# A change to a kernel

A Trainium2 kernel in raw Bass. Each change is traced through the code before it is run; then its result is given, and at the end why.

## The inputs

From the reference program:

~~~python
D_MODEL = 1024
BATCH = 1
SEQ = 256
DEPTH = 2
GRID_W = 64
CTX_LEN = 256
HEAD_DIM = 64
ROPE_THETA = 10000.0
Q_BLOCK = 128
MLA_HEADS = 8
MLA_Q_RANK = 256
MLA_KV_RANK = 128
MLA_NOPE = 64
MLA_ROPE = 32
MLA_V = 64
SWA_HEADS = 8
SWA_KV_HEADS = 2
SWA_GROUP = SWA_HEADS // SWA_KV_HEADS
WINDOW = 128
DIFF_HEADS = D_MODEL // (2 * HEAD_DIM)
D_FF = 2816
ALPHA = (2 * DEPTH) ** 0.25
BETA = (8 * DEPTH) ** -0.25
LN_EPS = 1e-5
RMS_EPS = 1e-6
NEG_INF = -1e30
N_EVEN = (DEPTH + 1) // 2
N_ODD = DEPTH // 2
EVEN_Q_SIZES = (MLA_Q_RANK, SWA_HEADS * HEAD_DIM)
EVEN_KV_SIZES = (MLA_KV_RANK, MLA_ROPE, SWA_KV_HEADS * HEAD_DIM, SWA_KV_HEADS * HEAD_DIM)
EVEN_Q_COLS = sum(EVEN_Q_SIZES)
EVEN_IN = EVEN_Q_COLS + sum(EVEN_KV_SIZES)
EVEN_OUT = MLA_HEADS * MLA_V + SWA_HEADS * HEAD_DIM
DIFF_QK_COLS = DIFF_HEADS * 2 * HEAD_DIM
ODD_IN = 3 * DIFF_QK_COLS
ODD_OUT = DIFF_HEADS * 2 * HEAD_DIM
DEPTH_2 = 1
D_MIX = 2 * D_MODEL
D_SSD = D_MIX // 2
D_SC = D_MIX - D_SSD
CHUNK = 128
def setup_inputs(seed=0):
    out = dict(first_inputs(seed))
    for name, value in second_inputs(seed + 1).items():
        if name != "x":
            out[name + "_2"] = value
    return out
def setup_inputs(seed=0):
    import zlib
    import numpy as np
    out = dict(_drawn_inputs(seed))
    spreads = {}
    factors = {'b_mod': 4.126,
     'ffn_conv_b': 6.977,
     'mla_q_norm': 8.0,
     'mla_w_qb': 3.184,
     'mla_kv_norm': 8.0,
     'swa_sink': 8.0,
     'diff_lam_q1': 3.116,
     'diff_lam_k2': 5.614,
     'diff_subln_g': 35.689,
     'sc_norm_2': 3.288,
     'norm_ffn_2': 2.896,
     'router_group_b_2': 33.216,
     'router_expert_b_2': 3.875,
     'norm_final_2': 22.785}
    for name, (base, spread) in spreads.items():
        noise = np.random.default_rng([zlib.crc32(name.encode()), seed]).standard_normal(out[name].shape)
        drawn = base * np.exp(spread * noise) if base else spread * noise
        out[name] = __import__('jax').numpy.asarray(drawn.astype(out[name].dtype))
    for name, factor in factors.items():
        out[name] = (out[name] * factor).astype(out[name].dtype)
    return out
~~~

## The kernel

This version passes the check below. Parts that the changes do not touch are left out, as marked.

~~~python
import math
from contextlib import ExitStack, nullcontext
import numpy as np
import concourse.bass as bass
from concourse import mybir
F32 = mybir.dt.float32
F32R = mybir.dt.float32r
ALU = mybir.AluOpType
ACT = mybir.ActivationFunctionType
AX = mybir.AxisListType
D = 1024
F = 2816
NF = F // 128
S = 256
NT = 272
# ... lines 16 to 22 left out
SLOT = 2048
SPLITS = 3
ARENA = 16800
# ... lines 26 to 28 left out
AHEAD = 8704
SPARE = 14848
U_AT = 9 * SLOT
LOW_AT = 9 * SLOT + 16 * NT
YC_AT = U_AT + 16 * NT + 256
HALF = NF // 2
# ... lines 35 to 38 left out
    at, n = {}, 0
# ... lines 40 to 48 left out
        at[name] = (n, cols)
# ... lines 50 to 52 left out
    at, n = {}, 0
# ... lines 54 to 59 left out
        at[name] = (n, cols)
# ... lines 61 to 81 left out
def consts():
    at, n = const_layout()
# ... lines 84 to 97 left out
    put("maskb", np.where(i[None, :] >= i[:, None], 0, NEG).astype(np.float32))
    c64, s64 = rope_table(64)
    put("cos128", np.concatenate([c64, c64]))
    s64 = s64 * rope_signs(64)
    put("sin128", np.concatenate([s64, s64]))
    c32, s32 = rope_table(32)
    put("cos96", np.concatenate([np.ones((64, S), np.float32), c32]))
    put("sin96", np.concatenate([np.zeros((64, S), np.float32), s32 * rope_signs(32)]))
    put("ties", np.tile(ties().reshape(1, 32), (128, 1)))
    strip = np.zeros((128, 46), np.float32)
    strip[:64, 14] = strip[64:, 15] = 1 / 64
    put("strip", strip)
    strip = np.zeros((128, 35), np.float32)
    strip[:, 3] = 1 / 256
    put("strip4", strip)
    put("slot", np.tile((32 * np.argsort(TILES)[i // 32] + i % 32 + 1).astype(np.float32), (128, 1)))
    put("eps5", np.full((128, 1), 1e-5, np.float32))
# ... lines 115 to 123 stand in the diff
            return g, c - first, steps
RAW = ("qb", "kvb", "mod", "modc", "eg", "eu", "ed")
FIRST_TILES = ((0, 128, "kept.qa", 0), (128, 128, "kept.qa", 1), (256, 128, "kept.kv"), (320, 96, "kept.kr"),
               (416, 128, "kept.ks"), (544, 128, "kept.vs"))
FIRST = 672
def chunk_plan():
    p = []
    for i in range(4):
        if i == 0:
            p += [(("abk", 0), 2 * FIRST)]
        p += [(("modc", 2 * i), 2048), (("modc", 2 * i + 1), 2048)]
        if i < 3:
            p += [(("abk", i + 1), 2 * FIRST)]
    p += [(("abq", i), 2048) for i in range(2)]
    p += [(("mod", 0, i), 2048) for i in range(8, 12)]
    p += [(("kvb", 0), 768)]
    for half in range(2):
        p += [(("qb", half), 768)] + [(("kvb", 1), 256)] * half
    p += [(("mod", 0, i), 2048) for i in range(12, 24)]
    p += [(("about", i), 2048) for i in range(4)]
    p += ffn_plan(0)
# ... lines 145 to 151 stand in the diff
    for e in range(NP + 1):
        if e < NP:
            p += [(("eg", x, i), 2048) for i in range(2) for x in (e, partner(e))]
        down = [(("ed", x, i), 2048) for i in range(2) for x in (e - 1, partner(e - 1))] if e else []
        up = [(("eu", x, i), 2048) for i in range(2) for x in (e, partner(e))] if e < NP else []
        p += up + down if e == NP - 1 else down + up
    return p
def partner(p):
    return 4 * (3 - p // 4) + p % 4
def ffn_plan(l):
    p = []
    for half in range(2):
        for i in range(HALF):
            f = HALF * half + i
            p.append((("gu", l, f), 2048))
            if l == 0 and f == 1:
                p += [(("mod", 1, c), 2048) for c in MODS_FIRST[1:]]
            if l == 0 and f == 0:
                p.append((("mod", 1, MODS_FIRST[0]), 2048))
            if l == 1 and f == 0:
                p += [(("mod", 1, c), 2048) for c in MODS_LATE]
            if l == 0 and f in MOD_AT:
                p.append((("mod", 1, MOD_AT[f]), 2048))
# ... lines 175 to 184 left out
def host_chunk(x, key):
    kind = key[0]
    if kind == "mod":
# ... lines 188 to 212 left out
    if kind == "gu":
# ... lines 214 to 219 left out
    if kind == "din":
        return pack_k(x["diff_w_in"][0][:, 256 * key[1]:256 * key[1] + 256])
    if kind == "dout":
# ... lines 223 to 252 left out
    at, n = vec_layout()
# ... lines 254 to 296 left out
    def at(self, name, *key):
        if not self.final:
            return None, 1
        return self.final[name.split(".")[0]], self.value[(name,) + key]
# ... lines 301 to 322 left out
def build(nc, wts, xin, meta, vecs, conds, csts, gains, out):
# ... lines 324 to 326 left out
    index = {key: n for n, (key, _) in enumerate(plan)}
    with ExitStack() as ctx:
        sb = lambda name, shape: ctx.enter_context(nc.sbuf_tensor(name, shape, F32))
# ... lines 330 to 342 left out
        deep = nc.alloc_sbuf_tensor_at("deep", [128, deep_size], F32, offset=base)
        UHL = nc.alloc_sbuf_tensor_at("UHL", [128, 16 * NT], F32R, offset=base + 4 * U_AT)
# ... lines 345 to 347 left out
        arena = sb("arena", [128, ARENA])
        PARTS = nc.alloc_sbuf_tensor_at("parts", [128, 2 * HALF * 512], F32R, offset=base)
        ahead = nc.alloc_sbuf_tensor_at("ahead", [128, 2 * SLOT], F32, offset=base + 4 * AHEAD)
# ... lines 351 to 374 left out
        up, at = marks.up, marks.at
# ... lines 376 to 388 left out
        top = [0]
        def area(*shape):
            n = int(np.prod(shape))
            a = arena[:, top[0]:top[0] + n]
            top[0] += n
            assert top[0] <= ARENA, top[0]
            if len(shape) == 1:
                return a
            if len(shape) == 2:
                return a.rearrange("p (a b) -> p a b", a=shape[0])
            return a.rearrange("p (a b c) -> p a b c", a=shape[0], b=shape[1])
        def parts(n, width):
            h = lambda t: t[:, 0:n * width].rearrange("p (a b) -> p a b", a=n)
            return h(HH), h(HL)
        def at_k(p, k, *cols):
            return tuple(t[(slice(None), k) + (cols or (slice(None),))] for t in p)
# ... lines 405 to 412 stand in the diff
        spare_at = {SLOTS: 2048, SLOTS + 1: 4096, SLOTS + 2: 6144, SLOTS + 3: 8192, SLOTS + 4: 0}
        whole = [key[0] in RAW for key, _ in plan]
        turn, chunk_of_turn = [], []
        for n in range(len(plan)):
            turn.append(len(chunk_of_turn))
            if not whole[n]:
                chunk_of_turn.append(n)
        def landed(n):
            return s_w[slot_of[n]], 16 * slot_of[:n + 1].count(slot_of[n])
        def raw(n):
            s = slot_of[n]
            if n in beside:
                place, a = beside[n]
                return place[:, a:a + plan[n][1]]
            if s < SLOTS:
                return ring[:, s * SLOT:s * SLOT + plan[n][1]]
            return arena[:, spare_at[s]:spare_at[s] + plan[n][1]]
# ... lines 430 to 433 left out
        def act_high(e, n, ahead=3):
            for i in range(high_at[0], min(n + ahead, len(plan))):
                high_at[0] = i + 1
                if whole[i]:
                    continue
                e.wait_ge(*landed(i))
                if turn[i] >= SPLITS:
                    e.wait_ge(*at("used", chunk_of_turn[turn[i] - SPLITS]))
                e.activation(split_parts(i)[0], raw(i), ACT.Copy).then_inc(*up("high", i))
        def dve_low(e, n, ahead=2):
            short = plan[n][0][:2] == ("gu", 0) and plan[n][0][2] and n + 1 < len(plan) and plan[n + 1][0][0] == "mod"
            for i in range(low_at[0], min(n + (3 if short else ahead), len(plan))):
                low_at[0] = i + 1
                if whole[i]:
                    continue
                hi, lo = split_parts(i)
                e.wait_ge(*at("high", i))
                e.tensor_tensor(lo, raw(i), hi.bitcast(F32), ALU.subtract).then_inc(*up("low", i))
# ... lines 452 to 471 left out
                    t.then_inc(*(up("used", n) if m else up("tile", *name)))
# ... lines 473 to 489 left out
                        t.then_inc(*(up("used", cs[0]) if m else up("tile", *names[0])))
# ... lines 491 to 497 left out
                t.then_inc(*(up("used", cs[1]) if m else up("tile", *names[1])))
        pe_rows, act_rows, dve_rows = [], [None], []
        def pe_mod(e, l, c):
            g, k, steps = mod_step(l, c)
            n = index["mod", l, c]
            w = weights(e, n)
            b = banks.of["mod", l, g] if k else bank(e, "mod", l, g)
            for j in range(4):
                o = 2 * k if steps == 8 else 4 * k + 2 * (j // 2)
                t = e.matmul(ps[32 * j:32 * j + 32, b, :], scond[:, o:o + 32], w[:, 512 * j:512 * j + 512], start=k == 0,
                             stop=k == steps - 1)
            t.then_inc(*up("used", n))
            pe_mod_end(e)
            if k == steps - 1:
                banks.give(b, "mrow", l, g)
                pe_rows.append((l, g))
        def pe_mod_end(e):
            if pe_rows:
                l, g = pe_rows.pop()
                b = bank(e, "modT", l, g)
                e.wait_ge(*at("mrow", l, g))
                for m in range(4):
                    t = e.matmul(ps[:, b, 8 * m:8 * m + 8], mrow[:, 128 * m:128 * m + 128], cond[:, 16:24], start=True,
                                 stop=True)
                t.then_inc(*up("modT", l, g))
                banks.give(b, "mod_ready.sum", l, g)
        def act_mod(e, l, c):
            g, k, steps = mod_step(l, c)
            n = index["mod", l, c]
            act_high(e, n)
            if k == steps - 1:
                e.wait_ge(*at("used", n))
                if act_rows[0]:
                    e.wait_ge(*at("modT", *act_rows[0]))
                e.activation(mrow[:, :], B("mod", l, g), ACT.Copy).then_inc(*up("mrow", l, g))
                act_rows[0] = (l, g)
        def dve_mod(e, l, c):
            g, k, steps = mod_step(l, c)
            dve_low(e, index["mod", l, c])
            dve_mod_end(e)
            if k == steps - 1:
                dve_rows.append((l, g))
        def dve_mod_end(e):
            if dve_rows:
                l, g = dve_rows.pop()
                e.wait_ge(*at("modT", l, g))
                if l and g > 1:
                    o = modv[l][:, 8 * g + 16:8 * g + 24, :]
                    to = o.rearrange("p (j m) s -> p j m s", j=2)
                    turned = B("modT", l, g)[:, 0:32].rearrange("p (m j s) -> p j m s", m=4, j=4)
                    bm = cond[:, 88 + 8 * g:96 + 8 * g].rearrange("p (j m) -> p j m", j=2)
                    e.tensor_tensor(to, turned[:, 0:2], bm.unsqueeze(3).to_broadcast([128, 2, 4, 2]),
                                    ALU.add).then_inc(*up("mod_ready.half", l, g))
                    e.wait_ge(*at("mod_ready.half", l, g))
                    e.tensor_tensor(to, to, turned[:, 2:4], ALU.add).then_inc(*up("mod_ready.sum", l, g))
                    if g == 2:
                        e.wait_ge(*at("mod_ready.sum", l, g))
                        e.tensor_scalar(o, o, 1.0, None, ALU.add).then_inc(*up("mod_ready.one", l, g))
                    return
                bm = cond[:, 24 + 48 * l + 16 * g:40 + 48 * l + 16 * g].rearrange("p (j m) -> p j m", j=4)
                e.tensor_tensor(modv[l][:, 16 * g:16 * g + 16, :].rearrange("p (j m) s -> p j m s", j=4),
                                B("modT", l, g)[:, 0:32].rearrange("p (m j s) -> p j m s", m=4, j=4),
                                bm.unsqueeze(3).to_broadcast([128, 4, 4, 2]), ALU.add).then_inc(*up("mod_ready.sum", l, g))
                if g != 1:
                    o = modv[l][:, 8 if g == 0 else 32:16 if g == 0 else 40, :]
                    e.wait_ge(*at("mod_ready.sum", l, g))
                    e.tensor_scalar(o, o, 1.0, None, ALU.add).then_inc(*up("mod_ready.one", l, g))
# ... lines 565 to 597 left out
        def dve_fold(e, tag, l, sc, sh, gname, bname, lg):
            e.wait_ge(*modulation(l, sc // 8))
            e.wait_ge(*modulation(l, sh // 8))
            for s in range(2):
                e.tensor_tensor(fold[:, s, :], V(f"{gname}{lg}", 0, 8), modv[l][:, sc:sc + 8, s], ALU.mult)
                e.tensor_tensor(fold[:, 4 + s, :], V(f"{bname}{lg}", 0, 8), modv[l][:, sc:sc + 8, s],
                                ALU.mult).then_inc(*up("fold.shift", tag, s))
                e.wait_ge(*at("fold.shift", tag, s))
                e.tensor_tensor(fold[:, 2 + s, :], fold[:, 4 + s, :], modv[l][:, sh:sh + 8, s], ALU.add)
            e.tensor_scalar(lnc[:, 0, :], V(f"{gname}{lg}", 0, 8), ALPHA, None, ALU.mult)
            e.tensor_scalar(lnc[:, 1, :], V(f"{bname}{lg}", 0, 8), ALPHA, None, ALU.mult).then_inc(*up("fold", tag))
# ... lines 609 to 649 left out
        def pe_norm(e, N, between=(), warm=None):
# ... lines 651 to 654 left out
            for c in between[:1]:
                pe_mod(e, 1, c)
# ... lines 657 to 663 left out
            for c in between[1:]:
                pe_mod(e, 1, c)
# ... lines 666 to 687 left out
        def act_norm(e, N, y, full=True):
# ... lines 689 to 691 left out
            if tag in ROOT_FIRST:
                c = index[("dout", 3) if tag == "n10" else ("down", 1, 1, 7)]
                act_high(e, c, next_pair(c))
# ... lines 695 to 718 left out
        def dve_norm(e, N, y, full=True):
# ... lines 720 to 738 left out
            if tag == "n01":
                e.wait_ge(*at("used", index["mod", 1, MODS_LAST[0]]))
# ... lines 741 to 745 left out
                    center(j + 2)
                return
            H = parts(8, n)
            for j in range(9):
                if j < 8:
                    e.wait_ge(*at("scaled.centered", tag, j))
                    e.tensor_tensor(N.T8[:, j, :], y[:, j, :], unit, ALU.mult).then_inc(*up("scaled", tag, j))
                    center(j + 2)
                if j:
                    i = j - 1
                    e.wait_ge(*at("norm_high", tag, i))
                    e.tensor_tensor(H[1][:, i, :], N.HB[:, i % 3, :], H[0][:, i, :].bitcast(F32),
                                    ALU.subtract).then_inc(*up("norm_low", tag, i))
        def pe_out_pair(e, key, src, arrive, n, tag):
            c = index[key + (0,)]
            bs = [bank(e, "out", key, m) for m in range(2)]
# ... lines 762 to 767 stand in the diff
                pe_out_pair(e, key, src, arrive, n, tag)
            for i in range(1 if pair else 0, 8 // mt_per):
                c = index[key + (i,)]
                w = weights(e, c)
                width = plan[c][1] // nk
                for m in range(mt_per):
                    j = i * mt_per + m
                    b = bank(e, "out", key, j)
                    for k in range(nk):
                        if j == 0:
                            e.wait_ge(*at(*arrive(k)))
                        t = mm3(e, ps[:, b, 0:n], w, slice(width * k + 128 * m, width * k + 128 * m + 128),
                                at_k(src, k, slice(0, n)), k, nk)
                    t.then_inc(*(up("used", c) if m == mt_per - 1 else up("tile", *key, j)))
                    banks.give(b, "y", key if not mean else tag, j)
                    if N:
                        pe_out_sums(e, N, j, 1 if pair else 0)
            if N:
                for c in between:
                    pe_mod(e, 1, c)
                pe_seven_moments(e, N)
                pe_last_moments(e, N)
        def pe_out_sums(e, N, j, late):
            if j == 1 + late:
                pe_shift_sums(e, N)
            elif j == 2 + late:
                pe_shift(e, N)
        def next_pair(c):
            return [n for n in range(c + 1, len(plan)) if not whole[n]][1] + 1 - c
        def act_out_sums(e, N, j):
            if j == 0:
                act_shift(e, N)
            elif j == 2:
                for i in range(3):
                    act_squares(e, N, i)
            elif j > 2:
                act_squares(e, N, j)
        def act_out(e, key, mt_per, tag=None):
# ... lines 806 to 817 stand in the diff
            added = 1
# ... lines 819 to 825 stand in the diff
                    added = i * mt_per - 1
                if tag in NORMS and i == 8 // mt_per - 1:
                    for d in range(added, i * mt_per):
                        dve_add_moments(e, NORMS[tag], d)
                    added = i * mt_per
                dve_low(e, c, next_pair(c) if i in PAIR_AHEAD.get(tag, ()) else 2)
                for m in range(mt_per):
                    j = i * mt_per + m
                    if tag in NORMS and j == 7:
                        for d in range(added, 7):
                            dve_add_moments(e, NORMS[tag], d)
                    e.wait_ge(*(at("used", c) if m == mt_per - 1 else at("tile", *key, j)))
                    if j == 0:
                        e.wait_ge(*modulation(l, gt // 8))
                    if nxt:
                        e.wait_ge(*at(*nxt, j))
                    if j > 2 and tag in NORMS:
                        e.wait_ge(*at("center", tag, j))
                    for s, a, z in halves(n):
                        t = e.scalar_tensor_tensor(out=X[:, j, a:z], in0=B("out", key, j)[:, a:z],
# ... lines 846 to 851 stand in the diff
            h2 = lambda a: PARTS[:, a * HALF * 512:a * HALF * 512 + HALF * n].rearrange("p (a b) -> p a b", a=HALF)
            return h2(0), h2(1)
        class Ffn:
            def __init__(self, l, n, arrive, tag):
                area(2 * HALF * 512)
                self.l, self.n, self.arrive, self.tag = l, n, arrive, tag
                self.T, self.SG = area(3, n), area(3, n)
        def pe_ffn(e, F_):
            l, n = F_.l, F_.n
            H = parts(8, n)
            for half in range(2):
                if half == 0:
                    bs = [(bank(e, "gate", l, f), bank(e, "up", l, f)) for f in range(2)]
                    if l:
                        pe_warm(e, bs[0][0], 2, split_parts(index["gu", l, 0])[0])
                    four_tiles(e, [index["gu", l, f] for f in range(2)], [[ps[:, b, 0:n] for b in bf] for bf in bs], H,
                               [("gu", l, f) for f in range(2)], ("norm_low", F_.arrive), ("norm_high", F_.arrive))
                for i in range(HALF):
# ... lines 870 to 872 left out
                    else:
                        c = index["gu", l, f]
                        w = weights(e, c)
                        bg, bu = bank(e, "gate", l, f), bank(e, "up", l, f)
                        two_tiles(e, c, w, (ps[:, bg, 0:n], ps[:, bu, 0:n]), H, ("gu", l, f), False)
                    banks.give(bg, "conv", l, f, 1)
                    banks.give(bu, "gated", l, f)
                    if l == 0 and f in MOD_AT:
                        pe_mod(e, 1, MOD_AT[f])
                pe_mod_end(e)
                pe_out(e, ("down", l, half), HALF, ffn_parts(n), lambda k: ("part_low", l, HALF * half + k), n, 1, l, F_.tag,
                       half == 1)
        def through(l, f):
            return index["gu", l, f + 2] + 1 - index["gu", l, f]
        def act_ffn(e, F_, put_off):
            l, n = F_.l, F_.n
            H2 = ffn_parts(n)
            for half in range(2):
                for i in range(HALF):
                    f = HALF * half + i
                    z = f % 3
                    c = index["gu", l, f]
                    if l == 0 or i == 0:
                        act_high(e, c, through(l, f) if f < 2 else 3)
                    e.wait_ge(*at("tile", "gu", l, f))
# ... lines 898 to 905 left out
                    if l:
                        act_high(e, c, 4 if f else index["gu", 1, 3] + 1 - c)
# ... lines 908 to 913 left out
                    if l == 0 and f in MOD_AT:
                        act_mod(e, 1, MOD_AT[f])
                act_out(e, ("down", l, half), 1, F_.tag if half else None)
        def dve_ffn(e, F_, gt_from, fold_next=None):
# ... lines 918 to 920 left out
            for half in range(2):
                for i in range(HALF):
                    f = HALF * half + i
                    z = f % 3
                    c = index["gu", l, f]
                    g3 = B("gate", l, f)[:, 0:n].rearrange("p (s t) -> p s t", s=nh)
                    t3 = F_.T[:, z, :].rearrange("p (s t) -> p s t", s=nh)
                    if l == 0 or i == 0:
                        dve_low(e, c, through(l, f) if f < 2 else 2)
# ... lines 930 to 935 left out
                    if l and i < HALF - 1:
                        dve_low(e, c, 3)
# ... lines 938 to 941 left out
                    if l and f == 0:
                        dve_low(e, c, index["gu", 1, 3] + 1 - c)
# ... lines 944 to 946 left out
                    if l and i == HALF - 1:
                        dve_low(e, c, 3)
                    if l == 0 and f in MOD_AT:
                        dve_mod(e, 1, MOD_AT[f])
                dve_mod_end(e)
                if half and fold_next:
                    dve_fold(e, *fold_next)
# ... lines 954 to 1005 left out
        N10 = Norm("n10", 256)
# ... lines 1007 to 1009 left out
        F1 = Ffn(1, 256, "n10", "n11")
# ... lines 1011 to 1013 left out
        ROOT_FIRST = ("n10", "n11")
        PAIR_AHEAD = {"n00": (2, 3), "n01": (6, 7), "n10": (2,), "n11": (6,)}
        def pe_inputs(e):
# ... lines 1017 to 1023 left out
            for k in range(8):
# ... lines 1025 to 1029 left out
                for x, (c0, m, *name) in enumerate(FIRST_TILES):
# ... lines 1031 to 1038 left out
            for x, (_, _, *name) in enumerate(FIRST_TILES):
                banks.give(bs[x], *name)
            c = [index["abq", i] for i in range(2)]
            pe_mod(e, 0, 8)
# ... lines 1043 to 1047 left out
            pe_mod(e, 0, 9)
# ... lines 1049 to 1055 left out
            pe_mod(e, 0, 10)
            pe_tiles(e, c[1], ((0, 128, "kept.qs", 2),), False)
            pe_mod(e, 0, 11)
            pe_mod_end(e)
# ... lines 1060 to 1063 left out
        def pe_tiles(e, c, tiles, ends=True, n=512, halfway=None):
            w = weights(e, c)
            width = plan[c][1] // 8
            for x, (c0, m, *name) in enumerate(tiles):
# ... lines 1068 to 1072 left out
                t.then_inc(*(up("used", c) if ends and x == len(tiles) - 1 else up("tile", *name)))
# ... lines 1074 to 1077 left out
        def pe_rms(e, name, squares, ones):
            b = bank(e, "sums", name)
            for m, x in enumerate(squares):
# ... lines 1081 to 1107 left out
        def act_inputs(e):
            e.wait_ge(*COND)
            e.activation(scond[:, :], cond[:, 0:46], ACT.Silu).then_inc(*up("cond"))
            act_high(e, index["abk", 0], 1)
            act_block_mod(e, 0)
            for j in range(8):
# ... lines 1114 to 1116 left out
                if j % 2 == 0 and j < 6:
                    act_high(e, index["abk", j // 2 + 1], 1)
                if j == 6:
                    act_high(e, index["abq", 0], 1)
            done = [at("used", index["abk", 3]) if name[0] == "kept.vs" else at("tile", *name) for _, _, *name in FIRST_TILES]
# ... lines 1122 to 1131 left out
            act_high(e, c[1], 1)
# ... lines 1133 to 1143 left out
            for i in range(8, 12):
                act_mod(e, 0, i)
# ... lines 1146 to 1159 left out
        def dve_inputs(e):
            dve_low(e, index["abk", 0], 1)
            for j in range(8):
                dve_first_block(e, j)
                if j % 2 and j < 7:
                    dve_low(e, index["abk", j // 2 + 1], 1)
            c = [index["abq", i] for i in range(2)]
            dve_low(e, c[0], 1)
            dve_low(e, c[1], 1)
# ... lines 1169 to 1177 left out
            for i in range(8, 12):
                dve_mod(e, 0, i)
            dve_mod_end(e)
# ... lines 1181 to 1215 left out
        def pe_heads(e):
# ... lines 1217 to 1222 left out
            for i in range(len(UNITS) + 3):
# ... lines 1224 to 1229 left out
                if i in MODS_AT:
                    pe_mod(e, 0, MODS_AT[i])
                for j in turned_at(i):
                    pe_turn(e, j)
            pe_mod_end(e)
        def act_heads(e):
# ... lines 1236 to 1238 left out
            act_high(e, index["qb", 0])
            act_high(e, index["qb", 1])
            act_high(e, index["kvb", 1])
            for i in range(len(UNITS) + 4):
# ... lines 1243 to 1254 left out
                if i in MODS_AT:
                    act_mod(e, 0, MODS_AT[i])
        def dve_heads(e):
            for h in range(2):
                dve_queries(e, h)
            dve_low(e, index["qb", 1])
            for i in range(len(UNITS) + 4):
# ... lines 1262 to 1274 left out
                if i in MODS_AT:
                    dve_mod(e, 0, MODS_AT[i])
# ... lines 1277 to 1280 left out
            dve_low(e, index["kvb", 1])
            dve_mod_end(e)
# ... lines 1283 to 1306 left out
        def pe_scores(e, j):
# ... lines 1308 to 1317 left out
            for q in range(query_tiles(j)):
                q0 = 128 * qt if lat else 256 + 128 * q
                for s, h in enumerate(heads(UNITS[j])):
# ... lines 1321 to 1398 left out
        def pe_values(e, j):
# ... lines 1400 to 1405 left out
            for kt in range(nk):
                vt = kt if lat else kt + 2
                for s, h in enumerate(heads(UNITS[j])):
# ... lines 1409 to 1447 left out
        def pe_diff_inputs(e):
            b = [[bank(e, "kept.kd", 2 * i + m) for m in range(2)] for i in range(2)]
            four_tiles(e, [index["din", 4 + i] for i in range(2)], [[ps[:, x, :] for x in bi] for bi in b], HP,
# ... lines 1451 to 1453 left out
            pe_mod_end(e)
            for i in range(2, 4):
                c = index["din", 4 + i]
# ... lines 1457 to 1459 left out
            for i in range(4):
                n = index["din", 8 + i]
# ... lines 1462 to 1472 left out
                    t.then_inc(*(up("used", n) if c else up("tile", "vd", i)))
                    banks.give(b, "vd", i, c)
            for i in range(4):
                c = index["din", i]
# ... lines 1477 to 1483 left out
        def act_diff_inputs(e):
            put_off = [lambda j=j: act_residual(e, N01, X, j, 256) for j in range(8)]
            act_high(e, index["din", 4])
            for i in range(4):
                c = index["din", 4 + i]
                if i != 1:
                    act_high(e, c)
# ... lines 1491 to 1494 left out
                    act_keep(e, Kd[:, h, :], 128, ("kept.kd", h), at("used", c) if m else at("tile", "kept.kd", h))
            for go in put_off:
                go()
            for i in range(4):
                n = index["din", 8 + i]
                act_high(e, n)
                for c in range(0, 4, 2):
                    e.wait_ge(*(at("used", n) if c else at("tile", "vd", i)))
                    e.activation(Vd[:, c:c + 2, 256 * i:256 * i + 256], B("vd", i, c).rearrange("p (c n) -> p c n", c=2),
                                 ACT.Copy).then_inc(*up("vd", i, c))
            for i in range(4):
                c = index["din", i]
                act_high(e, c)
                for m in range(2):
                    h = 2 * i + m
                    act_keep(e, Qd[:, h, :], 128, ("kept.qd", h), at("used", c) if m else at("tile", "kept.qd", h), 256)
# ... lines 1511 to 1517 left out
            act_high(e, index["dout", 0], 2)
        def dve_diff_inputs(e):
            rope = lambda name, t, h: dve_rope(e, (name, h), t[:, h, :], 128, "cos128", "sin128", TMPD)
            dve_low(e, index["din", 4])
            for i in range(2, 4):
                dve_low(e, index["din", 4 + i])
# ... lines 1524 to 1526 left out
            for i in range(4):
                dve_low(e, index["din", 8 + i])
            for i in range(4):
                dve_low(e, index["din", i], 1 if i == 3 else 2)
# ... lines 1531 to 1545 left out
            lv = V("lam", 0, 256)
            for a in range(2):
                q, k = lv[:, 128 * a:128 * a + 64], lv[:, 128 * a + 64:128 * a + 128]
                t = e.tensor_tensor_reduce(out=SQ1[:, 64 * a:64 * a + 64], in0=q, in1=k, scale=1.0, scalar=0.0, op0=ALU.mult,
                                           op1=ALU.add, accum_out=lm[:, a:a + 1])
            t.then_inc(*up("lam.sums"))
        def dve_lam(e):
            e.wait_ge(*at("lam_exp"))
            e.tensor_tensor(lm[:, 4:5], lm[:, 3:4], lm[:, 2:3], ALU.subtract).then_inc(*up("lam.gap"))
            e.wait_ge(*at("lam.gap"))
            e.tensor_scalar(lm[:, 5:6], lm[:, 4:5], -LAM_INIT, None, ALU.add).then_inc(*up("lam"))
        HEADS = (range(6), range(6, 8))
        def pe_diff(e):
            pe_diff_values(e, 0)
            for i in range(3, 8):
                pe_diff_scores(e, i)
                if i > 3:
# ... lines 1563 to 1577 stand in the diff
            for h in HEADS[part]:
                b = bank(e, "spread", h)
                for qt in range(2):
                    t = e.matmul(ps[:, b, 128 * qt:128 * qt + 128], weight[:, qt, h:h + 1].to_broadcast([128, 128]),
                                 ident, start=True, stop=True)
                t.then_inc(*up("spread", h))
                banks.give(b, "od_unit", h)
        def act_diff(e):
            act_diff_turn(e, 1)
            act_diff_scores(e, 3)
            act_diff_values(e, 0)
            for i in range(4, 7):
                act_diff_scores(e, i)
                act_diff_turn(e, i - 2)
                act_diff_values(e, i - 3)
            act_diff_scores(e, 7, (0,))
            act_diff_turn(e, 5)
# ... lines 1595 to 1607 left out
        def act_diff_turn(e, j):
            if j >= 2:
                e.wait_ge(*at("diff_values", j - 2))
# ... lines 1611 to 1632 left out
        def dve_diff(e):
            e.tensor_scalar(sg, V("subln"), 1.0 - LAM_INIT, None, ALU.mult).then_inc(*up("diff_weighed.gain"))
            for i in range(3, 11):
# ... lines 1636 to 1639 left out
                elif i == 8:
                    dve_low(e, index["dout", 0], 1)
                e.wait_ge(*at("diff_values", i - 3))
                e.tensor_copy(Qd[:, i - 3, :], B("od", i - 3)[:, 0:256]).then_inc(*up("od", i - 3))
                if i == 9:
                    dve_head_limit(e, 0)
                    dve_head_weight(e, 0)
                    dve_low(e, index["dout", 1], 1)
# ... lines 1648 to 1660 left out
        def pe_diff_scores(e, j):
            e.wait_ge(*at("rope", "kept.qd", j))
            for qt in range(2):
                for a in range(2):
                    b = bank(e, "diff_scores", j, 2 * qt + a)
                    e.matmul(ps[:, b, :], Qd[64 * a:64 * a + 64, j, 128 * qt:128 * qt + 128], Kd[64 * a:64 * a + 64, j, :],
                             start=True, stop=True).then_inc(*up("diff_scores", j, 2 * qt + a))
                    banks.give(b, "diff_exp", j, 2 * qt + a)
        def dve_diff_scores(e, j):
            c0 = 4 * (j % 3)
            for i in range(4):
                e.wait_ge(*at("diff_scores", j, i))
                e.tensor_reduce(mx[:, c0 + i:c0 + i + 1], B("diff_scores", j, i), AX.X,
# ... lines 1674 to 1676 left out
        def act_diff_scores(e, j, qts=(0, 1)):
            c0, z = 4 * (j % 3), j % 3
            e.wait_ge(*at("diff_max.shift", j))
            for qt in qts:
                for a in range(2):
# ... lines 1682 to 1684 left out
                    e.activation(P3[z][:, qt, :] if a else PAD[:, z, qt, :], B("diff_scores", j, i), ACT.Exp,
# ... lines 1686 to 1710 left out
        def pe_diff_values(e, h):
# ... lines 1712 to 1716 left out
            t.then_inc(*up("diff_values", h))
# ... lines 1718 to 1816 left out
            t.then_inc(*(up("used", c) if m else up("tile", *name)))
        def win_done(f):
            c = index["win", f // 2]
            return at("used", c) if f % 2 else at("tile", "win", f)
# ... lines 1821 to 1846 left out
        def act_win(e):
# ... lines 1848 to 1862 left out
            for i in range(12):
                act_high(e, index["win", i])
# ... lines 1865 to 1893 left out
        def dve_win_tile(e, f):
# ... lines 1895 to 1900 left out
            for i, a in enumerate((2, 1, 0)):
# ... lines 1902 to 1907 left out
        def dve_win(e):
# ... lines 1909 to 1913 left out
            for i in range(12):
                dve_low(e, index["win", i])
# ... lines 1916 to 2227 left out
        def act_second_half(e):
            act_high(e, index["win", 12])
            act_win_tiles(e, (22, 23))
            for i in range(12):
# ... lines 2232 to 2237 left out
                if i < 11:
                    act_high(e, index["win", 13 + i])
# ... lines 2240 to 2242 left out
        def dve_second_half(e):
            dve_low(e, index["win", 12])
            dve_win_tile(e, 22)
            dve_win_tile(e, 23)
            for i in range(12):
# ... lines 2248 to 2251 left out
                if i < 11:
                    dve_low(e, index["win", 13 + i])
                if i:
                    dve_scan(e, 2 * i)
                if i == 10:
                    dve_low(e, index["wout", 1, 0])
            dve_scan(e, 23)
        def act_last_tiles(e):
# ... lines 2260 to 2262 left out
            act_high(e, index["wout", 1, 0])
            act_sc_norm(e, 6, 7)
        def dve_last_tiles(e):
# ... lines 2266 to 2269 left out
            dve_low(e, index["wout", 1, 1])
# ... lines 2271 to 2279 left out
                    t.then_inc(*(up("used", c) if m else up("tile", "wout", half, i)))
# ... lines 2281 to 2373 left out
        def act_wout(e):
            act_last_tiles(e)
            for i in range(3):
                act_high(e, (index["wout", 1, 1], index["wout", 1, 2], index["wout", 1, 3])[i])
# ... lines 2378 to 2380 left out
            for i in range(4):
                act_high(e, index["wout", 0, i])
# ... lines 2383 to 2385 left out
        def dve_wout(e):
# ... lines 2387 to 2389 left out
            for half in (1, 0):
                for i in range(4):
# ... lines 2392 to 2395 left out
                    else:
                        dve_low(e, c + 1 if half and i > 1 else c)
                    for m in range(2):
                        j = 2 * i + m
                        e.wait_ge(*(at("used", c) if m else at("tile", "wout", half, i)))
                        e.tensor_tensor(R[:, j, LATENT], R[:, j, LATENT], B("wout", half, j)[:, 0:NL],
                                        ALU.add).then_inc(*up("mixed", half, j))
                    if half and i == 0:
                        dve_low(e, index["wout", 1, 2])
# ... lines 2405 to 2421 left out
        XG = arena[:, AHEAD + 2048:AHEAD + 6144].rearrange("p (z k s) -> p z k s", z=2, k=8)
        junk = arena[:, 4096:6144].rearrange("p (c f) -> p c f", c=2)
        last_junk = arena[:, 2048:4096].rearrange("p (c f) -> p c f", c=2)
# ... lines 2425 to 2429 left out
        beats, beaten = arena[:, 5120:5280].rearrange("p (c r a b) -> p c r a b", c=2, r=5, a=4), area(2, 5, 4)
# ... lines 2431 to 2441 left out
        LAST_OUT = arena[:, 0:2048].rearrange("p (c f) -> p c f", c=2)
        OTHER = deep[:, 10 * SLOT:11 * SLOT], other_b[:, :]
        SGE = deep[:, 11 * SLOT:11 * SLOT + 512]
        assert 11 * SLOT + 512 <= YC_AT
        over_g = deep[:, 2 * SLOT:2 * SLOT + 4 * NL].rearrange("p (a b) -> p a b", a=4)
        over_c = deep[:, 2 * SLOT + 4 * NL:2 * SLOT + 5 * NL]
        over_t = deep[:, 3 * SLOT:4 * SLOT].rearrange("p (c f) -> p c f", c=2)
        over_u = deep[:, 4 * SLOT:5 * SLOT].rearrange("p (k t) -> p k t", k=8)
# ... lines 2450 to 2456 left out
        def dve_route(e):
# ... lines 2458 to 2472 left out
            e.tensor_tensor(beats, rows.unsqueeze(3).to_broadcast(whole), rows.unsqueeze(4).to_broadcast(whole),
                            ALU.subtract).then_inc(*up("route", "ahead"))
            e.wait_ge(*at("route", "ahead"))
# ... lines 2476 to 2487 left out
        def dve_places(e):
# ... lines 2489 to 2493 left out
            e.tensor_scalar(more[:, 0:8], b[:, 32:40], 32.0, 1.0, ALU.is_gt, ALU.add).then_inc(*up("route", "places"))
            e.tensor_scalar(sides[:, 0:NP], b[:, 32:40], 32.0, float(SLOT), ALU.is_le, ALU.mult)
            e.wait_ge(*at("route", "places"))
# ... lines 2497 to 2571 left out
        def pe_gather(e, q):
# ... lines 2573 to 2576 left out
            if q == 0:
# ... lines 2578 to 2583 left out
                for b, j in zip(bs, range(2)):
# ... lines 2585 to 2661 left out
        PLACES = ((deep, YC_AT),) + tuple((deep, 2 * SLOT * i) for i in range(5)) + ((under_x, 0),)
        def chunk_step(kind, p, i):
            return (index[kind, p, i] - first_expert) // 2
        def chunk_place(q):
            return PLACES[(q - 1) % DOUBLES] if q else (ahead, 0)
# ... lines 2667 to 2901 left out
        def pe_over(e):
# ... lines 2903 to 2914 left out
            for x in range(NE):
# ... lines 2916 to 2924 left out
                for y, kind in enumerate(("eg", "eu")):
                    e.wait_ge(s_over, 32 * (3 * x + y + 1))
                    for m in range(4):
                        b = over_bank(e, kind, x, m)
                        for k in range(8):
                            t = e.matmul(ps[:, b, 0:NL], deep[:, 512 * k + 128 * m:512 * k + 128 * m + 128], over_u[:, k, :],
# ... lines 2931 to 2934 left out
                for j in range(4):
                    n, c = divmod(j, 2)
                    b = over_bank(e, "ed", x, j)
                    for k in range(4):
# ... lines 2939 to 2941 left out
                        t = e.matmul(ps[:, b, :], over_g[:, k, 128 * c:128 * c + 128], deep[:, a:a + 512], start=k == 0, stop=k == 3)
# ... lines 2943 to 2986 left out
        def sp_over(e):
            for x in range(NE):
                for y, kind in enumerate(("eg", "eu", "ed")):
# ... lines 2990 to 2995 left out
                    for i in range(2):
                        m = index[kind, x, i]
                        side = (m - first_expert) % 2
                        e.dma_start(deep[:, i * SLOT:i * SLOT + SLOT],
# ... lines 3000 to 3033 left out
        def tensor_program(e):
# ... lines 3035 to 3037 left out
            pe_norm(e, N00, MODS_FIRST)
            pe_ffn(e, F0)
            pe_norm(e, N01, MODS_LAST)
            pe_diff_inputs(e)
            pe_diff(e)
            pe_out(e, ("dout",), 8, OD, "od_low", 256, 2, 1, "n10", pair=True,
                   between=MODS_LATE[:1])
            pe_norm(e, N10, MODS_LATE[1:])
            pe_ffn(e, F1)
            pe_norm(e, N11, (), index["win", 0])
            pe_win(e)
            pe_second_half(e)
            pe_wout(e)
            pe_routing(e)
            pe_experts(e)
        def scalar_program(e):
            e.dma_start(cond[:, :], conds).then_inc(s_cd, 16)
            act_inputs(e)
            act_heads(e)
            act_out(e, ("about",), 2, "n00")
            act_norm(e, N00, X)
            act_ffn(e, F0, [lambda j=j: act_residual(e, N00, X, j, 512) for j in range(8)])
            act_norm(e, N01, X)
# ... lines 3061 to 3066 stand in the diff
            act_ffn(e, F1, [lambda j=j: act_residual(e, N10, XL, j, 256) for j in range(8)])
            act_norm(e, N11, XL, False)
            act_win(e)
            act_second_half(e)
            act_wout(e)
            act_routing(e)
            act_experts(e)
            act_last_norm(e)
        def vector_program(e):
            dve_inputs(e)
            dve_heads(e)
            dve_fold(e, "n00", 0, 32, 24, "ln1g", "ln1b", 0)
            dve_out(e, ("about",), 512, 2, 0, 16, "n00", ("residual", "x"))
            dve_norm(e, N00, X)
            dve_ffn(e, F0, "n00", ("n01", 1, 8, 0, "ln2g", "ln2b", 0))
            dve_norm(e, N01, X)
            dve_mod(e, 1, MODS_LAST[-1])
# ... lines 3084 to 3090 stand in the diff
            dve_ffn(e, F1, "n10")
            dve_norm(e, N11, XL, False)
            dve_win(e)
            dve_second_half(e)
            dve_wout(e)
            dve_routing(e)
            dve_experts(e)
            dve_last_norm(e)
        offs = np.cumsum([0] + [128 * c for _, c in plan])
        whole_free = {("kvb", 0): ("key_tile", 2), ("qb", 0): ("query_tile", 3), ("qb", 1): ("query_tile", 7),
                      ("kvb", 1): ("key_tile", 6)}
        def slot_free(m):
            key = plan[m][0]
            if key[0] in ("mod", "modc"):
                return at("used", m)
            return at(*whole_free[key]) if whole[m] else at("low", m)
# ... lines 3107 to 3113 stand in the diff
            if q > DOUBLES:
                return [at("used.pair", q - DOUBLES)]
            place, a = PLACES[q - 1]
            if place is under_x:
                return [at("gather.logits"), at("mixed", 0, 7)]
            if a == YC_AT:
                return [at("used", index["wout", 1, 3])]
            return [slot_region_free(a // SLOT + side) for side in range(2)]
        def slot_region_free(place):
            if place < SLOTS:
                return slot_free([m for m in range(first_expert) if slot_of[m] == place][-1])
            if place < SLOTS + 2 * SPLITS:
                return at("used", [m for m in chunk_of_turn if turn[m] % SPLITS == (place - SLOTS) % SPLITS][-1])
            return at("used", index["wout", 0, 3])
        def load_double(e, n):
            q = (n - first_expert) // 2
# ... lines 3130 to 3148 left out
        def sync_program(e):
            for n, (key, c) in enumerate(plan):
# ... lines 3151 to 3160 left out
                if n in beside:
# ... lines 3162 to 3238 left out
~~~

## The check

Each version is built for the chip and then run in the instruction-level simulator with its race detector on. The run must end, and the outputs must be finite and agree with the reference within bounds. A version can fail by a data race, a semaphore race, a deadlock, NaN or inf, wrong values, a read of memory that it has not written, or a refusal by the build. The simulator fills memory that was never written with NaN and refuses most reads of bytes that still belong to an earlier tile.

## Change 1, to the kernel above

~~~diff
--- before.py
+++ after.py
@@ -115,9 +115,9 @@
     put("eps6", np.full((128, 1), 1e-6, np.float32))
     return c
 QPERM = [h + 4 * k for h in range(4) for k in range(2)]
-MODS_FIRST, MODS_LAST, MODS_LATE = range(4), range(16, 20), range(20, 24)
-MOD_AT = {f: 4 + i for i, f in enumerate((2, 3, 5, 6, 8, 9, 11, 12, 14, 15, 17, 18))}
-MOD_GROUPS = {0: ((0, 0, 8), (1, 8, 8), (2, 16, 8)), 1: ((0, 0, 8), (2, 8, 4), (1, 12, 8), (3, 20, 4))}
+MODS_FIRST, MODS_LAST, MODS_DIFF, MODS_LATE = range(4), range(12, 16), range(16, 20), range(20, 24)
+MOD_AT = {f: 4 + i for i, f in enumerate((2, 4, 6, 8, 11, 13, 15, 17))}
+MOD_GROUPS = {0: ((0, 0, 8), (1, 8, 8), (2, 16, 8)), 1: ((0, 0, 8), (1, 8, 8), (2, 16, 4), (3, 20, 4))}
 def mod_step(l, c):
     for g, first, steps in MOD_GROUPS[l]:
         if first <= c < first + steps:
@@ -145,7 +145,7 @@
     p += [(("din", 4), 2048), (("mod", 1, MODS_LAST[0]), 2048), (("din", 5), 2048)]
     p += [(("mod", 1, c), 2048) for c in MODS_LAST[1:]]
     p += [(("din", (6 + i) % 12), 2048) for i in range(10)]
-    p += [(("dout", i), 2048) for i in range(4)]
+    p += [(("dout", i), 2048) for i in range(3)] + [(("mod", 1, c), 2048) for c in MODS_DIFF] + [(("dout", 3), 2048)]
     p += ffn_plan(1)
     p += [(("win", i), 2048) for i in range(24)]
     p += [(("wout", half, i), 2048) for half in (1, 0) for i in range(4)]
@@ -405,8 +405,10 @@
         def halves(n):
             return ((0, 0, 256), (1, 256, 512)) if n == 512 else ((0, 0, 256),)
         first_expert = index["eg", 0, 0]
+        places = ((deep, U_AT + 2304), (deep, LOW_AT + 2304))
         beside = {index["mod", 1, MODS_FIRST[0]]: (arena, 8192), index["mod", 1, MODS_LAST[0]]: (deep, LOW_AT)}
-        beside.update({index["mod", 1, c]: (arena, 2048 * i) for i, c in enumerate(MODS_LATE)})
+        beside.update(zip((index["mod", 1, c] for c in MODS_DIFF), places + ((arena, 0), (arena, 2048))))
+        beside.update(zip((index["mod", 1, c] for c in MODS_LATE), places + ((arena, 4096), (arena, 6144))))
         ring_order = [n for n, (key, _) in enumerate(plan) if key[0] != "modc" and n < first_expert and n not in beside]
         in_ring = {n: i for i, n in enumerate(ring_order)}
         slot_of = [in_ring[n] % SLOTS if n in in_ring else SLOTS + plan[n][0][-1] % 5 for n in range(first_expert)]
@@ -762,6 +764,7 @@
             two_tiles(e, c, weights(e, c), [ps[:, b, 0:n] for b in bs], src, key + (0,), True, (arrive,))
             for m in range(2):
                 banks.give(bs[m], "y", tag, m)
+            pe_mod_end(e)
         def pe_out(e, key, nk, src, arrive, n, mt_per, l, tag, mean=True, pair=False, between=()):
             N = NORMS.get(tag) if mean else None
             if pair:
@@ -806,12 +809,12 @@
             for i in range(8 // mt_per):
                 c = index[key + (i,)]
                 if i < 8 // mt_per - 1 or tag not in ROOT_FIRST:
-                    act_high(e, c, next_pair(c) if tag and i == 8 // mt_per - 1 else 3)
+                    act_high(e, c, next_pair(c) if tag and i == 8 // mt_per - 1 or (tag, i) == ("n10", 1) else 3)
                 if tag:
                     for j in range(i * mt_per, i * mt_per + mt_per):
                         act_out_sums(e, NORMS[tag], j)
                         if tag == "n10" and j == 2:
-                            act_high(e, c, 4)
+                            act_high(e, c, index["gu", 1, 0] + 1 - c)
                     if i == 8 // mt_per - 2:
                         e.activation(small[:, 127:128], EPS5, ACT.Sqrt)
         def dve_out(e, key, n, mt_per, l, gt, tag, nxt):
@@ -819,7 +822,7 @@
             for i in range(8 // mt_per):
                 c = index[key + (i,)]
                 if tag == "n10":
-                    dve_low(e, c)
+                    dve_low(e, c, index["dout", 3] + 1 - c if i == 2 else 2)
                 if tag in NORMS and i * mt_per > 3:
                     for d in range(added, i * mt_per - 1):
                         dve_add_moments(e, NORMS[tag], d)
@@ -846,6 +849,10 @@
                                                    scalar=modv[l][:, gt + j, s:s + 1], in1=X[:, j, a:z], op0=ALU.mult,
                                                    op1=ALU.add)
                     t.then_inc(*up("y", tag, j))
+                    if j == 2 and tag == "n10":
+                        dve_mod(e, 1, MODS_DIFF[-1])
+                        dve_mod_end(e)
+                        dve_fold(e, "n10", 1, 32, 24, "ln1g", "ln1b", 1)
                     if j == 2 and tag in NORMS:
                         dve_shift(e, NORMS[tag], nxt)
         def ffn_parts(n):
@@ -1563,15 +1570,19 @@
                     pe_diff_values(e, i - 3)
                     pe_head_sum(e, i - 4)
                 pe_diff_turn(e, i - 2)
+            pe_mod(e, 1, MODS_DIFF[0])
             pe_diff_turn(e, 6)
             for h in (5, 6):
                 pe_diff_values(e, h)
                 pe_head_sum(e, h - 1)
             pe_diff_turn(e, 7)
             pe_head_sum(e, 6)
+            pe_mod(e, 1, MODS_DIFF[1])
             pe_diff_values(e, 7)
             pe_spread_weights(e, 0)
             pe_head_sum(e, 7)
+            for c in MODS_DIFF[2:]:
+                pe_mod(e, 1, c)
             pe_spread_weights(e, 1)
         def pe_spread_weights(e, part):
             e.wait_ge(*at("diff_weighed.head", part))
@@ -3061,6 +3072,7 @@
             act_mod(e, 1, MODS_LAST[-1])
             act_diff_inputs(e)
             act_diff(e)
+            act_mod(e, 1, MODS_DIFF[-1])
             act_out(e, ("dout",), 2, "n10")
             act_norm(e, N10, XL)
             act_mod(e, 1, MODS_LATE[-1])
@@ -3084,7 +3096,6 @@
             dve_mod_end(e)
             dve_diff_inputs(e)
             dve_diff(e)
-            dve_fold(e, "n10", 1, 32, 24, "ln1g", "ln1b", 1)
             dve_out(e, ("dout",), 256, 2, 1, 16, "n10", ("residual", "n01"))
             dve_norm(e, N10, XL)
             dve_mod(e, 1, MODS_LATE[-1])
@@ -3107,7 +3118,11 @@
         def beside_free(c):
             if c in MODS_FIRST:
                 return at("o_low", *out_key(len(UNITS) - 1))
-            return at("used", index["gu", 0, NF - 1]) if c in MODS_LAST else at("diff_values", 7)
+            if c in MODS_LAST:
+                return at("used", index["gu", 0, NF - 1])
+            if c in MODS_DIFF:
+                return at("used", index["din", 3]) if c < MODS_DIFF[2] else at("diff_scores", 7, 3)
+            return at("used", index["mod", 1, c - 4]) if c < MODS_LATE[2] else at("diff_values", 7)
         def double_free(q):
             if q == 0:
                 return [at("head_out", 15)]
~~~

### Trace

1. The diff in order:
 - Groups: MODS_LAST 12-15, MODS_DIFF 16-19, MODS_LATE 20-23. MOD_AT shrinks to 8 chunks. Layer 1 groups become (1,8,8), (2,16,4), (3,20,4).
 - Plan: dout 0-2, mod 16-19, dout 3.
 - `beside`: new places in `deep` and `arena` for chunks 16-21.
 - `pe_out_pair` gains `pe_mod_end(e)`.
 - `act_out` and `dve_out`: other look-aheads for tag n10.
 - `dve_out`: at j == 2 of n10 it runs `dve_mod`, `dve_mod_end` and the moved `dve_fold`.
 - `pe_diff`: four `pe_mod` calls.
 - `scalar_program`: `act_mod(e, 1, MODS_DIFF[-1])` before `act_out`.
 - `vector_program`: the fold is removed from before `dve_out`.
 - `beside_free`: new release conditions.

2. Does each chunk have one group and a PE trip? MOD_AT maps f = 2,4,6,8,11,13,15,17 to 4..11. Chunks 0-3 are FIRST, 12-15 LAST, 16-19 DIFF and 20-23 LATE. That is 24 in all. Chunk 19 gives g = 2, k = 3, steps = 4, so it is the last step of its group. For steps 4, `o = 4*k + 2*(j//2)` gives 12 or 14 at k = 3. The slice `o:o + 32` ends at 46, which is the width of the strip. This closes.

3. Group 1 of layer 1 still has 8 steps. `dve_mod_end` tests `l and g > 1`, so g = 1 takes the 16-wide path with bias columns 24+48+16 = 88 to 104. Group 2 uses 88+16 = 104 to 112 and writes modv 32:40, with 1 added when g == 2. Group 3 writes 40:48 from bias 112:120. The ranges are disjoint and the scale of the fold (sc = 32) lies in group 2. Values close.

4. Places. U_AT = 18432, LOW_AT = 22784. The new areas in `deep` are 20736-22784 and 25088-27136. The second ends at LOW_AT + 16*272 = 27136. Taking the high and low parts to start at U_AT and LOW_AT, a 512-wide set fills 4096 columns from each, so chunks 16 and 17 overlap it. They wait on `used` of din 3, the last din in the plan (din 4..11, 0..3). A 256-wide set fills only 2048, up to 20480 and 24832, below both areas. Chunks 20 and 21 wait on `used` of 16 and 17. These close.

5. Arena 0-4096 is released at `diff_scores 7, 3`. That fits Kd (8*512 = 4096 columns), but the lines that allocate Kd, Vd and Qd are left out. No fault is shown.

6. Semaphores outside the ring are `SLOTS + plan[n][0][-1] % 5`. Chunks 16..23 give 1,2,3,4,0,1,2,3. The pairs are 16/21, 17/22 and 18/23. Chunk 21 waits on `used` of 17, which follows PE's landed wait on 16. Chunk 22 waits on `diff_values 7`, issued by PE after chunk 17. Chunk 23 also waits on `diff_values 7`, but PE does `pe_mod` of 18 only after that. Can the DMA of 23 increment while PE still waits for 18? The Trainium skill page on DMA says that two DMAs in flight on one semaphore can satisfy a wait early. No printed line orders them, though lines 3151 to 3160 of `sync_program` are left out. This stays a possible semaphore race.

7. Now the added `act_mod(e, 1, MODS_DIFF[-1])`. Its first action is `act_high(e, n)` with ahead = 3 and n = index of mod 19. The plan after n is dout 3 at n+1 and gu(1,0) at n+2. `range(high_at[0], n + 3)` therefore includes gu(1,0) unless it was already done.

8. What does the high part of each wait for? The turns of non-whole chunks run dout 0 = T, dout 1 = T+1, dout 2 = T+2, dout 3 = T+3, gu(1,0) = T+4, because mod chunks are in RAW. With SPLITS = 3, `e.wait_ge(*at("used", chunk_of_turn[turn[i] - SPLITS]))` waits as follows:
 - dout 3 waits on `used` of dout 0.
 - gu(1,0) waits on `used` of dout 1.
 Only after this does ACT reach `e.activation(mrow[:, :], B("mod", l, g), ACT.Copy).then_inc(*up("mrow", l, g))`.

9. PE side. In `pe_diff`, the loop over MODS_DIFF[2:] ends with chunk 19. There `pe_mod` calls `pe_mod_end` first and then does `pe_rows.append((l, g))`, so (1, 2) is pending. `pe_spread_weights(e, 1)` does not pop it. `pe_out(..., pair=True)` calls `pe_out_pair`, whose two tiles use dout 0 and increment its `used`. This satisfies the dout 3 wait of step 8. Then comes the new `pe_mod_end(e)`: it pops (1, 2) and does `e.wait_ge(*at("mrow", l, g))`.

10. Is `used` of dout 1 raised before that wait? The loop is `for i in range(1 if pair else 0, 8 // mt_per)`. dout 1 is i = 1 and is raised by `up("used", c)` at m = 1, after `pe_out_pair` returns. So PE stands at mrow (1,2) before dout 1, and ACT stands at `used` of dout 1 before mrow (1,2). That is a cycle of two engines.

11. Could left-out lines 1595 to 1607 have advanced `high_at` past gu(1,0)? Doing so would need the same wait on `used` of dout 1, even earlier on ACT, since every high goes through this counter. The stall would only move earlier. If loading of gu(1,0) were late, ACT would stop at `landed` first; that does not help either.

12. The remaining look-aheads. `act_out` at i = 1 covers dout 3 through `next_pair`, and at j == 2 reaches gu(1,0), after PE can have done dout 1. These are sound, but ACT never gets to them. In `dve_out`, `dve_low` of dout 3 and the modT wait at j == 2 depend on the same mrow. The moved fold follows `dve_mod_end` and begins with waits on the `mod_ready` marks of its modulation, so its modulation is written before it is read. DVE cannot release PE, because PE's wait is for ACT alone.

13. Weighing. The cycle in steps 7 to 10 holds on every schedule: PE waits on mrow (1,2), and ACT waits on `used` of dout 1. The race of step 6 lies slightly earlier in the run but is only possible, with part of the loader unprinted. The forecast is a deadlock at the start of the dout projection, with the semaphore race as second choice.

Verdict before the run: it deadlocks (chance of passing: 5 in 100).

### Result

The version deadlocked.

~~~text
DeadlockException: Deadlock detected!
simulate(): machine quiescent with 22 timeline(s) still parked — deadlock:
  Core 0: PE waits for ACT, ACT waits for PE.
  The program has branches, so an instruction said to be still to come may never run.
  Core 0: PE is stuck at I-11717 (Matmult, kernel.py:522): mrow (Sem161) is 12 and must be >= 13. ACT I-1888 (Activation, kernel.py:534) would add 1, but comes 2 instructions after I-1885, where ACT is stuck; 1 more instruction would add to it.
  Core 0: ACT is stuck at I-1885 (Activation, kernel.py:444): used (Sem129) is 105 and must be >= 106. PE I-11777 (Matmult, kernel.py:466) would add 1, but comes 57 instructions after I-11717, where PE is stuck; 124 more instructions would add to it.
  Core 0: SP is stuck at I-305 (DMACopy, kernel.py:3178): low (Sem206) is 63 and must be >= 64. DVE I-5075 (TensorTensor, kernel.py:453) would add 1, but comes 2 instructions after I-5072, where DVE is stuck; 70 more instructions would add to it.
  Core 0: PL is stuck at I-708 (DMACopy, kernel.py:3199): head_out (Sem15
~~~

## Trying a fix

Steps 7 to 10 found it: PE at `mrow` 13 is the wait for (1, 2), ACT at `used` 106 the wait for dout 1. ACT must stop its look-ahead at dout 3. Step 6's possible race is also closed, by `used` of chunk 18.

~~~diff
--- before.py
+++ after.py
@@ -527,5 +527,5 @@
             g, k, steps = mod_step(l, c)
             n = index["mod", l, c]
-            act_high(e, n)
+            act_high(e, n, 2 if l and c == MODS_DIFF[-1] else 3)
             if k == steps - 1:
                 e.wait_ge(*at("used", n))
@@ -3123,4 +3123,6 @@
             if c in MODS_DIFF:
                 return at("used", index["din", 3]) if c < MODS_DIFF[2] else at("diff_scores", 7, 3)
+            if c == MODS_LATE[3]:
+                return at("used", index["mod", 1, c - 5])
             return at("used", index["mod", 1, c - 4]) if c < MODS_LATE[2] else at("diff_values", 7)
         def double_free(q):
~~~

ACT now waits at most on `used` of dout 0, raised before PE's mrow wait, and gu(1,0) is split at j == 2. Chunk 23 waits on chunk 18, which PE uses after diff_values 7, so its arena place stays protected. Remaining risks are bank order around modT, the unprinted modulation helper, and the arena layout under chunks 18 and 19, which the deadlock may have hidden. Chance of passing: 77 in 100.

The patched version passed the check.

The run confirms that stopping this `act_mod` at dout 3 cures the cycle; it was not run on a chip. Only ACT's early split of gu(1,0) is given up, and `act_out` makes it later. The `beside_free` hunk was not tested alone. It rests on a guess at left-out lines 3151 to 3160.

## Why change 1 failed

The rule comes from the code: on an in-order queue, a look-ahead wait must not depend on work that the peer issues behind a signal which this queue has yet to give. Before the change no `act_mod` stood between `act_diff` and `act_out`, and `pe_out_pair` held no `pe_mod_end`, so PE reached dout 1 without waiting for `mrow` there. A chip would hang too: the waits are real semaphore waits, and the Trainium skill page on hangs lists unsatisfiable waits as a cause.

The trace in hindsight. The forecast of a deadlock was right, and steps 7 to 10 decided it; they hold.

Step 6 left open whether chunk 23's load can meet the wait for 18 on a shared semaphore. The patched version adds a wait there, so its pass does not tell whether the version before it had that race. Step 5's doubt about arena 0-4096 rested on unprinted allocations; the patched version keeps those places, and the simulator found no fault there. Step 11 argued about left-out lines 1595 to 1607, but its conclusion holds whatever they advance.

To carry over. When a call that looks ahead in the plan is placed before a signal that another engine awaits, list every chunk the look-ahead reaches and check that each buffer-reuse wait is met by work the peer issues before its own wait.
